# A change to a kernel

A Trainium2 kernel in raw Bass. Each change is traced through the code before it is run; then its result is given, and at the end why.

## The inputs

From the reference program:

~~~python
D_MODEL = 1024
BATCH = 1
SEQ = 256
DEPTH = 2
GRID_W = 64
NA_HEADS = 8
NA_HEAD_DIM = 64
NA_WIDTH = NA_HEADS * NA_HEAD_DIM
NA_KR_MAX = 8
NA_KW = 16
HY_WIDTH = 512
HY_SHORT = 3
HY_POS_BANDS = 16
HY_POS_DIM = 1 + 2 * HY_POS_BANDS
HY_FFN_HIDDEN = 64
HY_DECAY_TARGET = 1e-2
HY_FAST_PCT = 0.3
HY_SLOW_PCT = 1.5
HY_FILTER_SCALE = 0.03
N_BRANCHES = 2
IN_WIDTH = 3 * NA_WIDTH + 3 * HY_WIDTH + N_BRANCHES * D_MODEL
PEER_HEADS = 8
PEER_NKEYS = 128
PEER_N = PEER_NKEYS * PEER_NKEYS
PEER_DKEY = 256
PEER_TOPK = 16
PEER_CHUNK = 128
EPS = 1e-6
kernel_name = "hybrid_na_hyena_peer_encoder"
_drawn_inputs = setup_inputs
def setup_inputs(seed: int = 0) -> dict:
    key = jax.random.key(seed)
    ks = iter(jax.random.split(key, 32))
    def nrm(shape, scale):
        return jax.random.normal(next(ks), shape, jnp.float32) * scale
    return {
        "x": nrm((BATCH, SEQ, D_MODEL), 1.0),
        "norm1_g": 1.0 + nrm((DEPTH, D_MODEL), 0.02),
        "w_in": nrm((DEPTH, D_MODEL, IN_WIDTH), D_MODEL ** -0.5),
        "gate_b": nrm((DEPTH, N_BRANCHES, D_MODEL), 0.02),
        "na_q_g": 1.0 + nrm((DEPTH, NA_HEAD_DIM), 0.02),
        "na_k_g": 1.0 + nrm((DEPTH, NA_HEAD_DIM), 0.02),
        "na_rpb": nrm((DEPTH, NA_HEADS, 2 * NA_KR_MAX - 1, 2 * NA_KW - 1), 0.02),
        "hy_conv_w": nrm((DEPTH, HY_SHORT, 3 * HY_WIDTH), HY_SHORT ** -0.5),
        "hy_conv_b": nrm((DEPTH, 3 * HY_WIDTH), 0.02),
        "hy_w1": nrm((DEPTH, HY_POS_DIM, HY_FFN_HIDDEN), HY_POS_DIM ** -0.5),
        "hy_b1": nrm((DEPTH, HY_FFN_HIDDEN), 0.02),
        "hy_freq": 1.0 + nrm((DEPTH, HY_FFN_HIDDEN), 0.02),
        "hy_w2": nrm((DEPTH, HY_FFN_HIDDEN, HY_FFN_HIDDEN), HY_FFN_HIDDEN ** -0.5),
        "hy_b2": nrm((DEPTH, HY_FFN_HIDDEN), 0.02),
        "hy_w3": nrm((DEPTH, HY_FFN_HIDDEN, 2 * HY_WIDTH), HY_FILTER_SCALE * HY_FFN_HIDDEN ** -0.5),
        "hy_bias": nrm((DEPTH, HY_WIDTH), 1.0),
        "w_up_na": nrm((DEPTH, NA_WIDTH, D_MODEL), NA_WIDTH ** -0.5),
        "w_up_hy": nrm((DEPTH, HY_WIDTH, D_MODEL), HY_WIDTH ** -0.5),
        "w_out": nrm((DEPTH, D_MODEL, D_MODEL), D_MODEL ** -0.5),
        "norm2_g": 1.0 + nrm((DEPTH, D_MODEL), 0.02),
        "peer_wq": nrm((DEPTH, D_MODEL, PEER_HEADS * PEER_DKEY), D_MODEL ** -0.5),
        "peer_subkeys": nrm((DEPTH, PEER_HEADS, 2, PEER_NKEYS, PEER_DKEY // 2), (PEER_DKEY // 2) ** -0.5),
        "peer_u": nrm((DEPTH, PEER_N, D_MODEL), D_MODEL ** -0.5),
        "peer_v": nrm((DEPTH, PEER_N, D_MODEL), D_MODEL ** -0.5),
    }
def setup_inputs(seed=0):
    import zlib
    import numpy as np
    out = dict(_drawn_inputs(seed))
    spreads = {}
    factors = {'gate_b': 8.0,
     'na_q_g': 8.0,
     'na_k_g': 8.0,
     'na_rpb': 8.0,
     'hy_b1': 8.0,
     'hy_freq': 8.0,
     'hy_b2': 8.0,
     'norm2_g': 8.0,
     'peer_wq': 2.918,
     'peer_subkeys': 2.918,
     'peer_u': 3.248,
     'peer_v': 2.905}
    for name, (base, spread) in spreads.items():
        noise = np.random.default_rng([zlib.crc32(name.encode()), seed]).standard_normal(out[name].shape)
        drawn = base * np.exp(spread * noise) if base else spread * noise
        out[name] = __import__('jax').numpy.asarray(drawn.astype(out[name].dtype))
    for name, factor in factors.items():
        out[name] = (out[name] * factor).astype(out[name].dtype)
    return out
~~~

## The kernel

This version passes the check below. Parts that the changes do not touch are left out, as marked.

~~~python
import math
from contextlib import ExitStack
import numpy as np
import concourse.bass as bass
from concourse import mybir
from concourse.alu_op_type import AluOpType as ALU
P = 128
D = 1024
S = 256
DEPTH = 2
GRID_W = 64
ROWS = S // GRID_W
NH = 8
HD = 64
KR_MAX = 8
KW = 16
HW = 512
BANDS = 16
POS = 1 + 2 * BANDS
FFN = 64
PH = 8
NK = 128
TOPK = 16
EPS = 1e-6
KT = D // P
TT = S // P
RING = 4
HT = D // 2
T_QK, T_V, T_HY, T_GATE = 0, 8, 12, 24
T_UP, T_OUT, T_WQ, T_U = 40, 48, 56, 72
T_VT = T_U + NK
TILES = T_VT + NK
# ... lines 33 to 41 left out
TOK = 4
# ... lines 43 to 45 left out
C_G1, C_G2, C_GB, C_QG, C_KG, C_CW, C_CB = 0, 8, 16, 32, 33, 34, 70
N_COLS = 82
QUAD = P // 4
# ... lines 49 to 56 left out
VECTOR_HEAD = 8
# ... lines 58 to 63 left out
TABLE_SCALE = 2.0 ** 12
EXPERT_SCALE = 2.0 ** 8
ROW_SCALE = 2.0 ** 6
PRODUCT_SCALE = ROW_SCALE * TABLE_SCALE
MAGIC = 1.5 * 2.0 ** 23
TWO_PI_HI = 6.28125
# ... lines 70 to 76 stand in the diff
    return sum(not made_by_vector(t) for t in range(tile + 1))
class Signal:
    def __init__(self, sem, per_layer):
        self.sem, self.per_layer = sem, per_layer
    def at(self, layer, count):
        return layer * self.per_layer + count
def encoder_kernel(nc, x_in, stream, subkeys, cols, ffn_cols, w1_in, w2_in, w3_in, skip_in, rpb_in,
                   pos_in, dft_in, decay_in, spread_in, mask_in, mats_in, iota_in, out):
    ctx = ExitStack()
    with ctx:
# ... lines 87 to 90 left out
        def sig(name, per_layer):
            return Signal(sem(name), per_layer)
# ... lines 93 to 103 left out
        iota = sb("iota", [P, P])
        iota_k = sb("iota_k", [P, TOPK])
        eps_col = sb("eps_col", [P, 1])
        iota_t = sb("iota_t", [P, NK, 2], FP16)
        cols_sb = sb("cols_sb", [P, DEPTH, N_COLS])
        half_gate_b = sb("half_gate_b", [P, DEPTH, 16])
# ... lines 110 to 118 left out
        bank = [ctx.enter_context(nc.psum_tensor(f"bank{i}", [P, 512], F32)) for i in range(8)]
        identity, mean_all, by_head = mats[:, 0, :], mats[:, 1, :], mats[:, 2, :]
        experts = arena[:, :].rearrange("p (j t) -> p j t", t=S)
        def part(kb, *dims, dt=F32):
            n = int(np.prod(dims))
            v = arena[:, int(kb * 256):int(kb * 256) + n]
            if dt != F32:
                v = v.bitcast(dt)
            names = "abcd"[:len(dims)]
            if len(dims) > 1:
                sizes = {c: d for c, d in zip(names[1:], dims[1:])}
                v = v.rearrange(f"p ({' '.join(names)}) -> p {' '.join(names)}", **sizes)
            return v
# ... lines 132 to 135 left out
        raw_hi = [None, halves("raw_hi1", 49), halves("raw_hi2", 8)]
        raw_lo = [None, halves("raw_lo1", 24), halves("raw_lo2", 16)]
# ... lines 138 to 145 left out
        v_tok = part(32, TT, HW)
        prod = part(36, TT, 2, HW)
# ... lines 148 to 154 stand in the diff
        w2 = part(73.25, FFN)
        ffn_col = part(73.5, 4)
# ... lines 157 to 162 stand in the diff
        probs_T = part(101, 2, TT, S)
        dft = part(105, 4, TT, P)
# ... lines 165 to 167 left out
        pos = part(118, TT, P)
# ... lines 169 to 190 left out
        best_all = part(126, TT, PH * TOPK)
        expd = part(127, TT, PH * TOPK)
        slots = norm_tmp[:, :, :].rearrange("p a b -> p (a b)").rearrange("p (t c s) -> p t c s", t=TT, c=3)
        keys_ps = bank[4][:, 0:NK]
        iota_ps = bank[4][:, NK:NK + TOPK]
        index_ps = bank[4][:, S:2 * S].rearrange("p (h s k) -> p h s k", s=2, k=TOPK)
        second_ps = bank[5][:, 0:PH * TOPK].rearrange("p (h k) -> p h k", k=TOPK)
# ... lines 198 to 203 stand in the diff
        attn_ps = [bank[7][:, 0:S]] * (NH // 2 - 1) + [bank[2][:, S:2 * S]]
        delta = [bank[2], bank[3], bank[4], bank[5]]
# ... lines 206 to 217 left out
        iota_in_sbuf = sem("iota_in_sbuf")
        mats_loaded = sem("mats_loaded")
        x_loaded = [sem(f"x_loaded{b}") for b in range(KT // 2)]
        net_in = sig("net_in", 16 * 4)
# ... lines 222 to 236 left out
        tile_done = sig("tile_done", TILES)
# ... lines 238 to 241 left out
        gate_bias_ready = sem("gate_bias_ready")
# ... lines 243 to 249 left out
        h_made = sig("h_made", KT)
        h_hi_ready = sig("h_hi_ready", KT)
        h_ready = sig("h_ready", KT)
        ffn_done = sig("ffn_done", 2)
        arg_ready = sig("arg_ready", 2)
        sin_done = sig("sin_done", 2)
        tile_copied = sig("tile_copied", 36)
        q2_ready = sig("q2_ready", 2 * PH)
        v_ready = sig("v_ready", 2)
# ... lines 259 to 262 left out
        v_scale_ready = sig("v_scale_ready", 1)
# ... lines 264 to 274 left out
        probs_ready = sig("probs_ready", NH)
        pT_done = sig("pT_done", NH)
# ... lines 277 to 316 left out
        dve_chain = sem("dve_chain")
# ... lines 318 to 323 left out
        def _(sp):
            def load(n, slot):
                sp.dma_start(ring[:, slot, :], stream[bass.ds(n, 1), :, :].rearrange("a p n -> (a p) n")
                             ).then_inc(ring_full[slot].sem, 16)
            def refill(l, i, group, slot):
                tile = (group - 1) * RING + slot
                if group:
                    low_wait(sp, l, i, tile)
                else:
                    low_wait(sp, l - 1, i, TILES + tile)
                load(i * RING + (l * TILES + group * RING + slot), slot)
            def layer_loads(l):
                at = slice(l, l + 1)
                def small(signal, dst, src):
                    sp.dma_start(dst, src).then_inc(signal.sem, 16)
                def offsets(r):
                    qt, p0 = r // 2, (r % 2) * GRID_W
                    small(tables_in, bias[p0:p0 + GRID_W, qt, :, :].rearrange("c h s -> c (h s)"),
                          rpb_in[at, r, :, :, :, :].rearrange("a c h k n -> (a c) (h k n)"))
                if l:
                    sp.wait_ge(x_summed.sem, x_summed.at(l - 1, 1))
# ... lines 345 to 359 left out
                for slot in range(RING):
                    refill(l, 0, 2, slot)
                    if slot == 0:
                        small(table_in, dft, dft_in)
                    elif slot == 2:
                        small(tables_in, mask, mask_in)
                for r in range(ROWS):
                    for slot in (2 * (r % 2), 2 * (r % 2) + 1):
# ... lines 368 to 376 stand in the diff
            def load_x(b):
                two = slice(2 * b, 2 * b + 2)
                sp.dma_start(xT[:, two, :], x_in[:, two, :]).then_inc(x_loaded[b], 16)
            def load_half(tile, half):
                columns = slice(half * HT, (half + 1) * HT)
                sp.dma_start(ring[:, tile, columns], stream[tile:tile + 1, :, columns].rearrange("a p n -> (a p) n")
# ... lines 383 to 392 left out
            sp.dma_start(mats[:, :, :], mats_in).then_inc(mats_loaded, 16)
            load(3, 3)
            sp.dma_start(iota[:, :], iota_in).then_inc(iota_in_sbuf, 16)
# ... lines 396 to 400 left out
            def store(n, b, tokens):
                two = slice(2 * b, 2 * b + 2)
                sp.wait_ge(x_summed.sem, x_summed.at(DEPTH - 1, n))
                sp.dma_start(out[:, two, tokens], xT[:, two, tokens]).then_inc(stored, 16)
# ... lines 405 to 409 left out
            sp.wait_ge(stored, 16 * 6)
        @block.gpsimd
        def _(pool):
            def pool_low(l, i, tile):
                slot = tile % RING
                pool.wait_ge(ring_scaled.sem, ring_scaled.at(l, i * RING + scaled_by_scalar(tile)))
                pool.tensor_tensor(w_lo[:, slot, :], ring[:, slot, :], w_hi[:, slot, :], ALU.subtract
                                   ).then_inc(low_by_pool.sem, 1)
            def head_bias(l, h):
                if h == 0:
                    pool.wait_ge(tables_in.sem, tables_in.at(l, tables_in.per_layer))
                pool.tensor_tensor(bias[:, :, h, :], bias[:, :, h, :],
# ... lines 422 to 428 stand in the diff
                    for s in range(RING):
                        pool_low(l, i, T_U + s)
# ... lines 431 to 440 left out
        def _(act):
            steps = [0]
            def high_wait(l, i, tile):
                slot = ring_full[tile % RING]
                act.wait_ge(slot.sem, slot.at(l, i * 16 + 16 * (tile // RING + 1)))
                if tile >= RING:
                    act.wait_ge(tile_done.sem, tile_done.at(l, i * RING + (tile + 1 - RING)))
                elif l:
                    act.wait_ge(tile_done.sem, tile_done.at(l - 1, TILES + tile + 1 - RING))
            def high_part(l, i, tile):
                high_wait(l, i, tile)
                slot = tile % RING
                nc.scalar.activation(w_hi[:, slot, :], ring[:, slot, :], ACT.Copy, scale=TABLE_SCALE
                                     ).then_inc(hi_ready.sem, 1)
            def scale_tile(tile):
                slot = tile % RING
# ... lines 457 to 467 left out
            act.dma_start(cols_sb[:, :, :], cols).then_inc(cols_in, 16)
            def act_layer(l):
                n_split = [0]
                col = cols_sb[:, l, :]
# ... lines 472 to 476 left out
                def link(ins):
                    steps[0] += 1
                    ins.then_inc(act_chain, 1)
                    act.wait_ge(act_chain, steps[0])
# ... lines 481 to 486 left out
                def split_behind(tile):
                    assert n_split[0] == tile + RING
                    split_next()
                def raw_high(n, k, src):
                    gain = (C_G1, C_G2)[n - 1]
                    nc.scalar.activation(raw_hi[n][:, k, :], src, ACT.Copy,
                                         scale=col[:, gain + k:gain + k + 1]).then_inc(raw_hi_ready.sem, 1)
# ... lines 494 to 522 left out
                def norm_high(n, pairs):
                    for b in pairs:
                        act.wait_ge(h_made.sem, h_made.at(l, (n - 1) * (KT // 2) + b + 1))
                        nc.scalar.activation(act_hi[:, 2 * b:2 * b + 2, :].rearrange("p a t -> p (a t)"),
                                             h_ps[b % 2][:, :], ACT.Copy).then_inc(h_hi_ready.sem, 1)
# ... lines 528 to 559 left out
                for m in range(8):
# ... lines 561 to 564 left out
                    nc.scalar.activation(qk_sq[:, m, :], bank[m % 4][:, 0:S], ACT.Square, scale=1.0 / PRODUCT_SCALE
                                         ).then_inc(tile_copied.sem, 1)
                    split_behind(T_QK + m)
                    if 4 <= m <= 6:
                        norm_high(1, ((0,), (1, 2), (3,))[m - 4])
                def hyena_in(n):
                    if l == 0 and n == 0:
# ... lines 572 to 620 stand in the diff
                            link(last)
                    last.then_inc(exp_done.sem, 1)
                def keep_even(ri):
                    act.wait_ge(zf_done.sem, zf_done.at(l, 2 * ri + 1))
                    nc.scalar.activation(z_even[:, ri, :], bank[4 + 2 * ri][:, :], ACT.Copy
# ... lines 626 to 631 left out
                if l == 0:
                    act.wait_ge(gate_bias_ready, 1)
                for h in range(NH):
                    gate(2 * h)
                    act.wait_ge(pT_done.sem, pT_done.at(l, h + 1))
                    nc.scalar.activation(probs_T[:, h % 2, :, :], bank[6][:, :].rearrange(
                        "p (k q) -> p k q", k=TT), ACT.Copy).then_inc(pT_ready.sem, 1)
# ... lines 639 to 651 left out
                def merged_high(m):
                    act.wait_ge(merged_sum.sem, merged_sum.at(l, m + 1))
                    dst = act_hi[:, m, :] if m < 4 else merged_hi[:, m - 4, :]
                    nc.scalar.activation(dst, bank[m % 4][:, S:2 * S], ACT.Copy, scale=1.0 / TABLE_SCALE
                                         ).then_inc(merged_hi_ready.sem, 1)
                def mixed_high(ct):
                    act.wait_ge(mixed_made.sem, mixed_made.at(l, ct + 1))
                    nc.scalar.activation(act_hi[:, 4 + ct, :].rearrange("p (t e) -> p e t", e=TT),
                                         bank[4 + ct][:, 0:S].rearrange("p (e t) -> p e t", e=TT), ACT.Copy,
                                         scale=ROW_SCALE).then_inc(mixed_hi_ready.sem, 1)
# ... lines 662 to 689 left out
                for n in range(8):
                    tt, g = n // 4, n % 4
                    act.wait_ge(score_done.sem, score_done.at(l, n + 1))
                    nc.scalar.activation(s_all[:, tt, g * 512:(g + 1) * 512], bank[4 + g][:, :], ACT.Copy,
                                         scale=1.0 / PRODUCT_SCALE).then_inc(score_copied.sem, 1)
# ... lines 695 to 770 left out
        def _(dve):
# ... lines 772 to 775 left out
            def low_part(l, i, tile):
                slot = tile % RING
                dve.wait_ge(hi_ready.sem, hi_ready.at(l, i * RING + (tile + 1)))
                V.scalar_tensor_tensor(w_lo[:, slot, :], ring[:, slot, :], TABLE_SCALE, w_hi[:, slot, :],
                                       ALU.mult, ALU.subtract).then_inc(low_by_vector.sem, 1)
# ... lines 781 to 789 left out
            def dve_layer(l):
                col = cols_sb[:, min(l, DEPTH - 1), :]
                def link(ins):
                    count[0] += 1
                    ins.then_inc(dve_chain, 1)
                    dve.wait_ge(dve_chain, count[0])
# ... lines 796 to 818 left out
                def make_h(n, b):
                    gain = (C_G1, C_G2)[n - 1]
                    if b >= 2:
                        dve.wait_ge(h_ready.sem, h_ready.at(l, (n - 1) * (KT // 2) + b - 1))
# ... lines 823 to 826 left out
                    ins.then_inc(h_made.sem, 1)
                def h_low(n, b):
                    dve.wait_ge(h_hi_ready.sem, h_hi_ready.at(l, (n - 1) * (KT // 2) + b + 1))
                    two = slice(2 * b, 2 * b + 2)
                    V.tensor_tensor(act_lo[:, two, :].rearrange("p a t -> p (a t)"), h_ps[b % 2][:, :],
                                    act_hi[:, two, :].rearrange("p a t -> p (a t)"),
                                    ALU.subtract).then_inc(h_ready.sem, 1)
                def normalised(n, between):
                    make_h(n, 0)
                    make_h(n, 1)
                    between(0)
                    h_low(n, 0)
                    make_h(n, 2)
                    between(1)
                    h_low(n, 1)
                    make_h(n, 3)
                    between(2)
                    h_low(n, 2)
                    between(3)
                    h_low(n, 3)
                def attention_parts(p):
                    dve.wait_ge(pv_done.sem, pv_done.at(l, p + 1))
                    link(V.tensor_scalar(attn_hi[:, p, :], attn_ps[p], 1.0 / TABLE_SCALE, None, ALU.mult))
                    V.scalar_tensor_tensor(attn_lo[:, p, :], attn_ps[p], 1.0 / TABLE_SCALE, attn_hi[:, p, :],
# ... lines 851 to 863 stand in the diff
                    V.tensor_scalar(v_out[:, 1, :], bank[5][:, :], 1.0 / (EXPERT_SCALE * TABLE_SCALE), None, ALU.mult
                                    ).then_inc(sum_by_dve.sem, 1)
                def x_pair(b):
                    return xT[:, 2 * b:2 * b + 2, :].rearrange("p a t -> p (a t)")
                def add_delta(b, dst):
                    dve.wait_ge(delta_done.sem, delta_done.at(l - 1, b + 1))
                    V.tensor_tensor(dst, delta[b][:, :], x_pair(b), ALU.add).then_inc(x_summed.sem, 1)
# ... lines 871 to 875 left out
                if l == DEPTH:
# ... lines 877 to 879 left out
                    for tt in range(TT):
                        for b in (2, 3):
# ... lines 882 to 885 left out
                            dst = xT[:, 2 * b:2 * b + 2, tt * P:(tt + 1) * P]
                            V.tensor_tensor(dst, last_turned(tt, b), dst, ALU.add).then_inc(x_summed.sem, 1)
# ... lines 888 to 917 left out
                for tile in range(RING, VECTOR_HEAD - 1):
                    low_part(l, 0, tile)
                inverse_rms(1)
                low_part(l, 0, VECTOR_HEAD - 1)
                link(V.reciprocal(v_rms[:, 1, :], v_rms[:, 0, :]))
                link(V.scalar_tensor_tensor(v_tmp_ps, v_ms_ps, EPS, v_rms[:, 1, :], ALU.add, ALU.mult))
# ... lines 924 to 933 stand in the diff
                                           ALU.mult, ALU.add).then_inc(taps_added.sem, 1)
                def normalise_qk(n):
                    dve.wait_ge(spread_done.sem, spread_done.at(l, n + 1))
                    gain = C_QG if n < 2 else C_KG
                    V.scalar_tensor_tensor(qk_n[:, 2 * n:2 * n + 2, :].rearrange("p a t -> p (a t)"),
# ... lines 939 to 952 stand in the diff
                                ).then_inc(qk_var_ready.sem, 1)
                dve.wait_ge(qk_root.sem, qk_root.at(l, 1))
# ... lines 955 to 969 stand in the diff
                                ).then_inc(dft_lo_ready.sem, 1)
                conv(2)
                conv(3)
# ... lines 973 to 986 left out
                conv(4)
                conv(5)
                for ri in range(2):
                    dve.wait_ge(even_kept.sem, even_kept.at(l, ri + 1))
                    dve.wait_ge(spec_done.sem, spec_done.at(l, 2 * ri + 2))
                    even, odd = even_part[:, ri, :], bank[5 + 2 * ri][:, :]
# ... lines 993 to 998 stand in the diff
                    link(V.scalar_tensor_tensor(scores[:, h % 2, :, :],
                                                bank[4 + h % 2][:, :].rearrange("p (a t) -> p a t", a=TT),
                                                HD ** -0.5, bias[:, :, h, :], ALU.mult, ALU.add))
                    V.tensor_reduce(soft[:, h % 2, 0, :], scores[:, h % 2, :, :], AX, ALU.max, negate=True
# ... lines 1003 to 1011 stand in the diff
                    ins.then_inc(probs_ready.sem, 1)
                conv(6)
                conv(7)
                head_scores(0)
# ... lines 1016 to 1021 stand in the diff
                    if p:
                        attention_parts(p - 1)
                    normalise_probs(2 * p + 1)
# ... lines 1025 to 1037 stand in the diff
                                    ).then_inc(z_lo_ready.sem, 1)
                def mixed_halves(ri):
# ... lines 1040 to 1042 left out
                    link(V.tensor_tensor(first, z_even[:, ri, :], second, ALU.add))
# ... lines 1044 to 1068 left out
                def up_product(m):
                    if m % 2:
                        dve.wait_ge(tile_done.sem, tile_done.at(l, T_UP + m // 2 + 1))
                    else:
                        dve.wait_ge(up_half.sem, up_half.at(l, m // 2 + 1))
                def gated_attention(m):
                    up_product(m)
                    V.scalar_tensor_tensor(merged[:, m, :], gates[:, m, :], 1.0, bank[m % 4][:, 0:S],
                                           ALU.add, ALU.mult).then_inc(up_used.sem, 1)
# ... lines 1078 to 1301 left out
        def _(pe):
            T = nc.tensor
            def pe_layer(l):
# ... lines 1305 to 1320 left out
                def contract(out_, i, tile, wait=None, parts=(act_hi, act_lo)):
                    hi, lo = parts
                    high_ready(i, tile)
                    for k in range(KT):
                        if wait is not None:
                            wait(k)
                        for moving in (hi, lo):
                            T.matmul(out_, weights(w_hi, tile, k), moving[:, k, :], start=(k == 0 and moving is hi),
                                     stop=False, skip_group_check=True)
                    parts_ready(i, tile)
                    for k in range(KT):
                        ins = T.matmul(out_, weights(w_lo, tile, k), hi[:, k, :], start=False, stop=(k == KT - 1),
                                       skip_group_check=True)
                    return ins
                def trunk_part(n):
                    def wait(k):
                        pe.wait_ge(raw_ready.sem, raw_ready.at(l, (n - 1) * KT + k + 1))
                    return wait
# ... lines 1339 to 1347 stand in the diff
                        if l:
                            pe.wait_ge(x_kept.sem, x_kept.at(l - 1, 4))
                        for tt in range(TT):
                            T.matmul(v_ms_ps[:, tt:tt + 1], norm_tmp[:, 1, tt * P:(tt + 1) * P],
                                     mean_all[:, 0:1], start=True, stop=True, skip_group_check=True)
                    T.matmul(bank[4][:, 0:S], mean_all, norm_tmp[:, 1, :], start=True, stop=True,
# ... lines 1354 to 1356 left out
                def spread_scales():
                    for i in range(2):
                        for j in range(4):
                            rows = slice(j * QUAD, (j + 1) * QUAD)
# ... lines 1361 to 1364 left out
                def first_parts(tile, half, high):
                    if l or half:
                        (high_ready if high else parts_ready)(0, tile)
                    else:
                        pe.wait_ge((head_hi if high else head_lo)[tile], 1)
# ... lines 1370 to 1380 left out
                def first_second_halves():
# ... lines 1382 to 1400 left out
                    for tile in range(HEAD):
                        for k in ks[2:]:
                            ins = row_parts(tile, w_hi, raw_lo[1], k, raw_ready)
                        ins.then_inc(tile_done.sem, 1)
                def first_low_rows(tile, half):
# ... lines 1406 to 1409 left out
                    if half:
                        ins.then_inc(tile_done.sem, 1)
# ... lines 1412 to 1430 left out
                for m in range(HEAD, 8):
                    if m < 4 and l:
                        pe.wait_ge(x_kept.sem, x_kept.at(l - 1, m - 1))
# ... lines 1434 to 1481 stand in the diff
                for n in range(4):
                    sd, e = n // TT, n % TT
# ... lines 1484 to 1490 stand in the diff
                    T.matmul(out_, dft_lo[:, ri, e, :], hi, start=False, stop=False)
                    return T.matmul(out_, dft_hi[:, ri, e, :], lo, start=False, stop=True)
# ... lines 1493 to 1497 left out
                def head_pair(p):
                    if p:
                        pe.wait_ge(scores_ready.sem, scores_ready.at(l, 2 * p))
                    for qt in range(TT):
                        for j in range(2):
                            rows = slice(j * HD, (j + 1) * HD)
                            ins = T.matmul(bank[4 + j][:, qt * S:(qt + 1) * S], qk_n[rows, p, qt * P:(qt + 1) * P],
# ... lines 1505 to 1515 stand in the diff
                    pe.wait_ge(z_ready.sem, z_ready.at(l, 1))
                    pe.wait_ge(scores_ready.sem, scores_ready.at(l, NH))
                    for tt in range(TT):
                        for ct in range(4):
                            ins = T.transpose(bank[4 + tt][:, ct * P:(ct + 1) * P],
# ... lines 1521 to 1526 left out
                for h in range(NH):
                    project(T_GATE + 2 * h, 20 + 2 * h)
                    pe.wait_ge(probs_ready.sem, probs_ready.at(l, h + 1))
# ... lines 1530 to 1535 left out
                    ins.then_inc(pT_done.sem, 1)
# ... lines 1537 to 1556 left out
                def up(n, wait=None):
                    for j in (0, 1):
# ... lines 1559 to 1564 left out
                        for k in range(4):
                            if wait is not None:
                                wait(k)
                            first, parts = (0, (attn_hi, attn_lo)) if n < 4 else (4, (act_hi, act_lo))
# ... lines 1569 to 1760 left out
    pos = np.concatenate([t, np.cos(f * w), -np.sin(f * w)], axis=-1).astype(f32)
# ... lines 1762 to 1783 left out
    iota = np.tile(np.arange(P, dtype=f32), (P, 1))
# ... lines 1785 to 1842 left out
~~~

## The check

Each version is built for the chip and then run in the instruction-level simulator with its race detector on. The run must end, and the outputs must be finite and agree with the reference within bounds. A version can fail by a data race, a semaphore race, a deadlock, NaN or inf, wrong values, a read of memory that it has not written, or a refusal by the build. The simulator fills memory that was never written with NaN and refuses most reads of bytes that still belong to an earlier tile. The race detector takes semaphore waits and drains, with what follows from them, as order. Queue order serves between TensorE's matmuls and transposes, except in the row-tile case below; on another engine it does not order a compute instruction's write after an earlier compute instruction's read, whatever the distance. It also counts as data races, when nothing orders them, two engines on one PSUM bank and 32-partition quadrant, reads included; two matmuls from different row tiles of one tiling mode into one bank and quadrant; and two Pool instructions in which different Q7 cores both read or both write the same 16 partitions, the cores being counted from each operand's start partition. A wait on an engine's compute instruction covers its earlier compute instructions. Most reads of SBUF or PSUM bytes last written under another tensor's name are refused, padding included.

## Change 1, to the kernel above

~~~diff
--- before.py
+++ after.py
@@ -70,7 +70,7 @@
 TWO_PI_LO = 2.0 * math.pi - TWO_PI_HI
 PI_BELOW = 3.1415925
 def made_by_vector(tile):
-    return tile < VECTOR_HEAD or tile >= T_VT
+    return tile < VECTOR_HEAD or tile >= T_VT or (T_GATE <= tile < T_UP and tile % 2 == 1)
 def lows_by_engine(tile):
     return sum(made_by_vector(t) == made_by_vector(tile) for t in range(tile + 1))
 def scaled_by_scalar(tile):
@@ -148,7 +148,7 @@
         z_even = part(44, 2, HW)
         u = part(49, 12, S)
         gates = part(61, 16, S)
-        h1, h2, arg, turns = part(61, P), part(62, P), part(63, P), part(64, P)
+        h1, h2, arg = part(61, P), part(62, P), part(63, P)
         w3 = part(65, 2, HW)
         w3_sd = part(69, 2, HW)
         w1 = part(73, FFN)
@@ -157,6 +157,7 @@
         bias = part(77, TT, NH, S)
         scores = part(93, 2, TT, S)
         probs = part(97, 2, TT, S)
+        exp_ps = [bank[n][:, S:2 * S] for n in range(4)]
         qk_tmp = part(93, 3, S)
         spread = part(97, 2, P)
         even_part = part(69, 2, HW)
@@ -198,6 +199,7 @@
         second_of_ps = bank[5][:, P:2 * P]
         weight_ps = bank[4][:, S:S + WEIGHT_PARTS * P]
         v_out = part(8, 4, 512)
+        net_ps, angle, turns = bank[3][:, S:S + P], bank[2][:, S:S + P], bank[2][:, S + P:2 * S]
         ms_ps, rms_ps = bank[4][:, 0:S], bank[4][:, S:2 * S]
         v_ms_ps, v_tmp_ps = bank[5][:, 0:TT], bank[5][:, TT:2 * TT]
         h_ps = [bank[6], bank[7]]
@@ -368,9 +370,12 @@
                         refill(l, 0, 3 + r // 2, slot)
                         if slot % 2 == 0:
                             offsets(r)
-                with sp.Fori(0, T_VT // RING + 1 - 5) as i:
+                for group in range(5, T_UP // RING + 1):
                     for slot in range(RING):
-                        refill(l, i, 5, slot)
+                        refill(l, 0, group, slot)
+                with sp.Fori(0, (T_VT - T_UP) // RING) as i:
+                    for slot in range(RING):
+                        refill(l, i, T_UP // RING + 1, slot)
                 with sp.Fori(0, GROUPS - 1 - T_VT // RING) as i:
                     for slot in range(RING):
                         refill(l, i, T_VT // RING + 1, slot)
@@ -422,7 +427,8 @@
                                    mask.unsqueeze(1).to_broadcast([P, TT, S]), ALU.add).then_inc(bias_ready.sem, 1)
             def pool_layer(l):
                 for tile in range(VECTOR_HEAD, T_U):
-                    pool_low(l, 0, tile)
+                    if not made_by_vector(tile):
+                        pool_low(l, 0, tile)
                     if MASK_AT <= tile < MASK_AT + NH:
                         head_bias(l, tile - MASK_AT)
                 with pool.Fori(0, NK // RING) as i:
@@ -572,49 +578,53 @@
                         act.wait_ge(taps_scaled, 1)
                     tile_wait(T_HY + n)
                     middle, shift = C_CW + 3 * n + 1, C_CB + n
-                    nc.scalar.activation(u[:, n, :], bank[n % 4][:, 0:S], ACT.Identity, scale=col[:, middle:middle + 1],
+                    nc.scalar.activation(u[:, n, :], bank[(n + 2) % 4][:, 0:S], ACT.Identity, scale=col[:, middle:middle + 1],
                                          bias=col[:, shift:shift + 1]).then_inc(tile_copied.sem, 1)
                     split_behind(T_HY + n)
                 def sine(n, dst):
                     act.wait_ge(arg_ready.sem, arg_ready.at(l, n))
-                    nc.scalar.activation(dst, arg, ACT.Sin).then_inc(sin_done.sem, 1)
+                    nc.scalar.activation(dst, angle, ACT.Sin).then_inc(sin_done.sem, 1)
                 split_behind(T_V)
                 split_behind(T_V + 1)
+                split_behind(T_V + 2)
                 act.wait_ge(qk_var_ready.sem, qk_var_ready.at(l, 1))
                 root(qk_tmp, rms_ps, P, qk_root.sem)
                 sine(1, h1)
-                split_behind(T_V + 2)
                 split_behind(T_V + 3)
                 act.wait_ge(v_scale_ready.sem, v_scale_ready.at(l, 1))
                 for tt in range(TT):
-                    nc.scalar.activation(v_tok[:, tt, :], bank[6 + tt][:, :], ACT.Copy,
+                    nc.scalar.activation(v_tok[:, tt, :], bank[tt][:, :], ACT.Copy,
                                          scale=v_rms[:, 2, tt:tt + 1]).then_inc(v_ready.sem, 1)
+                for n in range(2):
+                    hyena_in(n)
                 sine(2, h2)
                 act.wait_ge(table_in.sem, table_in.at(l, table_in.per_layer))
                 nc.scalar.activation(dft_hi, dft[:, 0:2, :, :], ACT.Copy).then_inc(dft_hi_ready.sem, 1)
-                for n in range(4):
+                for n in range(2, 5):
                     hyena_in(n)
                 for n in range(4):
                     act.wait_ge(filters_ready.sem, filters_ready.at(l, n + 1))
                     nc.scalar.activation(filters_hi[:, n, :], filters[:, n // TT, n % TT, :], ACT.Copy
                                          ).then_inc(filters_hi_ready.sem, 1)
-                for n in range(4, 7):
+                for n in range(5, 8):
                     hyena_in(n)
                 for ri in range(2):
                     act.wait_ge(spec_done.sem, spec_done.at(l, 2 * ri + 1))
                     nc.scalar.activation(even_part[:, ri, :], bank[4 + 2 * ri][:, :], ACT.Copy
                                          ).then_inc(even_kept.sem, 1)
-                for n in range(7, 10):
+                for n in range(8, 10):
                     hyena_in(n)
                 def gate(m):
                     tile_wait(T_GATE + m)
-                    nc.scalar.activation(gates[:, m, :], bank[m % 4][:, 0:S], ACT.Tanh, scale=0.5 / PRODUCT_SCALE,
+                    nc.scalar.activation(gates[:, m, :], bank[(m + 2) % 4][:, 0:S], ACT.Tanh, scale=0.5 / PRODUCT_SCALE,
                                          bias=half_gate_b[:, l, m:m + 1]).then_inc(tile_copied.sem, 1)
                     split_behind(T_GATE + m)
                 def head_exp(h):
                     act.wait_ge(scores_ready.sem, scores_ready.at(l, h + 1))
+                    if h >= 2:
+                        act.wait_ge(probs_ready.sem, probs_ready.at(l, h - 1))
                     for qt in range(TT):
-                        last = nc.scalar.activation(probs[:, h % 2, qt, :], scores[:, h % 2, qt, :], ACT.Exp,
+                        last = nc.scalar.activation(exp_ps[2 * (h % 2) + qt], scores[:, h % 2, qt, :], ACT.Exp,
                                                     bias=soft[:, h % 2, 0, qt:qt + 1],
                                                     accum_out=soft[:, h % 2, 1, qt:qt + 1])
                         if qt == 0:
@@ -851,13 +861,13 @@
                                            ALU.mult, ALU.subtract).then_inc(attn_ready.sem, 1)
                 def sine_argument(n, b):
                     dve.wait_ge(ffn_done.sem, ffn_done.at(l, n))
-                    link(V.tensor_scalar(arg, bank[5][:, 0:P], ffn_col[:, b:b + 1], ffn_col[:, 1:2],
+                    link(V.tensor_scalar(arg, net_ps, ffn_col[:, b:b + 1], ffn_col[:, 1:2],
                                          ALU.add, ALU.mult))
                     link(V.tensor_scalar(turns, arg, 1.0 / (2.0 * math.pi), MAGIC, ALU.mult, ALU.add))
                     link(V.tensor_scalar(turns, turns, MAGIC, None, ALU.subtract))
                     link(V.scalar_tensor_tensor(arg, turns, -TWO_PI_HI, arg, ALU.mult, ALU.add))
                     link(V.scalar_tensor_tensor(arg, turns, -TWO_PI_LO, arg, ALU.mult, ALU.add))
-                    V.tensor_scalar(arg, arg, PI_BELOW, -PI_BELOW, ALU.min, ALU.max
+                    V.tensor_scalar(angle, arg, PI_BELOW, -PI_BELOW, ALU.min, ALU.max
                                     ).then_inc(arg_ready.sem, 1)
                 def sum_copy():
                     dve.wait_ge(v_sum.sem, v_sum.at(l - 1, 1))
@@ -924,10 +934,14 @@
                 link(V.scalar_tensor_tensor(v_tmp_ps, v_tmp_ps, -0.5, v_rms[:, 1, :], ALU.mult, ALU.mult))
                 V.scalar_tensor_tensor(v_rms[:, 2, :], v_tmp_ps, 1.5, v_rms[:, 1, :], ALU.add, ALU.mult
                                        ).then_inc(v_scale_ready.sem, 1)
-                normalised(1, lambda s: None)
+                def first_sine(s):
+                    if s == 1:
+                        dve.wait_ge(net_in.sem, net_in.at(l, net_in.per_layer))
+                        sine_argument(1, 0)
+                normalised(1, first_sine)
                 def conv(n):
                     dve.wait_ge(tile_copied.sem, tile_copied.at(l, 8 + n + 1))
-                    w, rows = C_CW + 3 * n, bank[n % 4]
+                    w, rows = C_CW + 3 * n, bank[(n + 2) % 4]
                     link(V.scalar_tensor_tensor(u[:, n, 1:S], rows[:, 0:S - 1], col[:, w:w + 1], u[:, n, 1:S],
                                                 ALU.mult, ALU.add))
                     V.scalar_tensor_tensor(u[:, n, 0:S - 1], rows[:, 1:S], col[:, w + 2:w + 3], u[:, n, 0:S - 1],
@@ -939,14 +953,6 @@
                                            qk_raw[:, 2 * n:2 * n + 2, :].rearrange("p a t -> p (a t)"),
                                            col[:, gain:gain + 1], bank[4 + n][:, :], ALU.mult, ALU.mult
                                            ).then_inc(qk_ready.sem, 1)
-                if l == 0:
-                    dve.wait_ge(iota_in_sbuf, 16)
-                    V.tensor_copy(iota_k[:, :], iota[:, 0:TOPK])
-                    V.tensor_copy(iota_t[:, :, :], iota[:, :].unsqueeze(2).to_broadcast([P, NK, 2]))
-                    V.tensor_scalar(half_gate_b[:, :, :], cols_sb[:, :, C_GB:C_GB + 16], 0.5, None, ALU.mult
-                                    ).then_inc(gate_bias_ready, 1)
-                dve.wait_ge(net_in.sem, net_in.at(l, net_in.per_layer))
-                sine_argument(1, 0)
                 dve.wait_ge(ss_done.sem, ss_done.at(l, 1))
                 link(V.tensor_tensor(rms_ps, ms_ps, norm_tmp[:, 2, :], ALU.mult))
                 V.tensor_tensor(rms_ps, rms_ps, norm_tmp[:, 2, :], ALU.mult
@@ -955,15 +961,15 @@
                 link(refine(qk_tmp, rms_ps, ms_ps, ms_ps, P))
                 V.tensor_tensor(qk_tmp[:, 2, :], ms_ps, norm_tmp[:, 2, :], ALU.mult
                                 ).then_inc(qk_scale_ready.sem, 1)
-                dve.wait_ge(sin_done.sem, sin_done.at(l, 1))
-                sine_argument(2, 2)
                 dve.wait_ge(taps_in.sem, taps_in.at(l, taps_in.per_layer))
                 V.tensor_tensor(w3_sd[:, 0, :], w3[:, 0, :], w3[:, 1, :], ALU.add)
                 V.tensor_tensor(w3_sd[:, 1, :], w3[:, 0, :], w3[:, 1, :], ALU.subtract
                                 ).then_inc(w3_ready.sem, 1)
+                dve.wait_ge(sin_done.sem, sin_done.at(l, 1))
+                sine_argument(2, 2)
+                conv(0)
                 for n in range(4):
                     normalise_qk(n)
-                conv(0)
                 conv(1)
                 dve.wait_ge(dft_hi_ready.sem, dft_hi_ready.at(l, 1))
                 V.tensor_tensor(dft_lo, dft[:, 0:2, :, :], dft_hi.bitcast(F32), ALU.subtract
@@ -993,6 +999,12 @@
                     V.tensor_tensor(spectrum[:, ri, 0, :], even, odd, ALU.add)
                     first, second = (odd, even) if ri else (even, odd)
                     V.tensor_tensor(spectrum[:, ri, 1, :], first, second, ALU.subtract).then_inc(spec_ready.sem, 1)
+                if l == 0:
+                    dve.wait_ge(iota_in_sbuf, 16)
+                    V.tensor_copy(iota_k[:, :], iota[:, 0:TOPK])
+                    V.tensor_copy(iota_t[:, :, :], iota[:, :].unsqueeze(2).to_broadcast([P, NK, 2]))
+                    V.tensor_scalar(half_gate_b[:, :, :], cols_sb[:, :, C_GB:C_GB + 16], 0.5, None, ALU.mult
+                                    ).then_inc(gate_bias_ready, 1)
                 def head_scores(h):
                     dve.wait_ge(scores_done.sem, scores_done.at(l, h + 1))
                     dve.wait_ge(bias_ready.sem, bias_ready.at(l, h + 1))
@@ -1003,9 +1015,11 @@
                                     ).then_inc(scores_ready.sem, 1)
                 def normalise_probs(h):
                     dve.wait_ge(exp_done.sem, exp_done.at(l, h + 1))
+                    if h >= 2:
+                        dve.wait_ge(pT_done.sem, pT_done.at(l, h - 1))
                     link(V.reciprocal(soft[:, h % 2, 2, :], soft[:, h % 2, 1, :]))
                     for qt in range(TT):
-                        ins = V.tensor_scalar(probs[:, h % 2, qt, :], probs[:, h % 2, qt, :],
+                        ins = V.tensor_scalar(probs[:, h % 2, qt, :], exp_ps[2 * (h % 2) + qt],
                                               soft[:, h % 2, 2, qt:qt + 1], None, ALU.mult)
                         if qt == 0:
                             link(ins)
@@ -1016,6 +1030,7 @@
                 head_scores(1)
                 conv(8)
                 conv(9)
+                low_part(l, 0, T_GATE + 1)
                 conv(10)
                 normalise_probs(0)
                 for p in range(NH // 2):
@@ -1025,13 +1040,16 @@
                     if p + 1 < NH // 2:
                         if p == 0:
                             conv(11)
+                            low_part(l, 0, T_GATE + 3)
                         head_scores(2 * p + 2)
                         head_scores(2 * p + 3)
                         if p == 0:
                             dve.wait_ge(taps_added.sem, taps_added.at(l, 12))
                             V.tensor_tensor(zT[:, :, :], u[:, 4:8, :], u[:, 8:12, :], ALU.mult
                                             ).then_inc(z_ready.sem, 1)
+                        low_part(l, 0, T_GATE + 4 * p + 5)
                         normalise_probs(2 * p + 2)
+                        low_part(l, 0, T_GATE + 4 * p + 7)
                 for tt in range(TT):
                     dve.wait_ge(z_hi_ready.sem, z_hi_ready.at(l, tt + 1))
                     V.tensor_tensor(z_lo[:, tt, :], bank[4 + tt][:, :], z_hi[:, tt, :].bitcast(F32), ALU.subtract
@@ -1339,9 +1357,14 @@
                 def project(tile, m, wait=None, parts=(act_hi, act_lo)):
                     if 12 <= m < 24:
                         pe.wait_ge(taps_added.sem, taps_added.at(l, m - 11))
+                    elif 10 <= m < 12:
+                        pe.wait_ge(v_ready.sem, v_ready.at(l, m - 9))
+                    elif 8 <= m < 10:
+                        pe.wait_ge(tile_copied.sem, tile_copied.at(l, m - 1))
                     elif m >= 4:
                         pe.wait_ge(tile_copied.sem, tile_copied.at(l, m - 3))
-                    contract(bank[m % 4][:, 0:S], 0, tile, wait=wait, parts=parts).then_inc(tile_done.sem, 1)
+                    at = bank[(m if m < 8 else m + 2) % 4][:, 0:S]
+                    contract(at, 0, tile, wait=wait, parts=parts).then_inc(tile_done.sem, 1)
                 def mean_square(n):
                     pe.wait_ge(sum_ready.sem, sum_ready.at(l, n))
                     if n == 1:
@@ -1434,48 +1457,45 @@
                     if m == 7:
                         pe.wait_ge(net_in.sem, net_in.at(l, net_in.per_layer))
                     project(T_QK + m, m, first_mean if m == 4 else None, raw_parts(1))
-                pe.wait_ge(v_scale_ready.sem, v_scale_ready.at(l, 1))
                 for e in range(TT):
-                    ins = T.matmul(bank[5][e * FFN:(e + 1) * FFN, 0:P], w1[0:POS, :], pos[0:POS, e, :],
+                    ins = T.matmul(net_ps[e * FFN:(e + 1) * FFN, :], w1[0:POS, :], pos[0:POS, e, :],
                                    start=True, stop=True)
                 ins.then_inc(ffn_done.sem, 1)
+                pe.wait_ge(tile_copied.sem, tile_copied.at(l, 6))
                 for n in range(4):
-                    if n == 1:
+                    if n == 3:
                         pe.wait_ge(tile_copied.sem, tile_copied.at(l, 8))
+                        pe.wait_ge(v_scale_ready.sem, v_scale_ready.at(l, 1))
                         for i in range(2):
                             for j in range(4):
                                 ins = T.matmul(bank[4][j * QUAD:(j + 1) * QUAD, 0:S], head_columns(i),
                                                qk_sq[:, 2 * j + i, :], start=(i == 0), stop=(i == 1))
                         ins.then_inc(ss_done.sem, 1)
-                    if n == 0:
-                        pe.wait_ge(h_ready.sem, h_ready.at(l, KT // 2))
                     parts_ready(0, T_V + n)
                     for half in range(2):
                         k, columns = 2 * n + half, slice(half * HT, (half + 1) * HT)
                         high, low = (w_[:, (T_V + n) % RING, columns] for w_ in (w_hi, w_lo))
                         for tt in range(TT):
                             tokens = slice(tt * P, (tt + 1) * P)
-                            T.matmul(bank[6 + tt][:, :], raw_hi[1][:, k, tokens], high, start=(k == 0), stop=False)
-                            T.matmul(bank[6 + tt][:, :], raw_hi[1][:, k, tokens], low, start=False, stop=False)
-                            ins = T.matmul(bank[6 + tt][:, :], raw_lo[1][:, k, tokens], high, start=False,
+                            T.matmul(bank[tt][:, :], raw_hi[1][:, k, tokens], high, start=(k == 0), stop=False)
+                            T.matmul(bank[tt][:, :], raw_hi[1][:, k, tokens], low, start=False, stop=False)
+                            ins = T.matmul(bank[tt][:, :], raw_lo[1][:, k, tokens], high, start=False,
                                            stop=(k == KT - 1))
                     ins.then_inc(tile_done.sem, 1)
-                    if n == 3:
-                        pe.wait_ge(arg_ready.sem, arg_ready.at(l, 1))
-                        pe.wait_ge(sin_done.sem, sin_done.at(l, 1))
-                        for e in range(TT):
-                            rows = slice(e * FFN, (e + 1) * FFN)
-                            ins = T.matmul(bank[5][rows, 0:P], w2[rows, :], h1[rows, :], start=True, stop=True)
-                        ins.then_inc(ffn_done.sem, 1)
+                pe.wait_ge(h_ready.sem, h_ready.at(l, KT // 2))
                 project(T_HY, 8)
                 project(T_HY + 1, 9)
+                pe.wait_ge(arg_ready.sem, arg_ready.at(l, 1))
+                pe.wait_ge(sin_done.sem, sin_done.at(l, 1))
+                for e in range(TT):
+                    rows = slice(e * FFN, (e + 1) * FFN)
+                    ins = T.matmul(net_ps[rows, :], w2[rows, :], h1[rows, :], start=True, stop=True)
+                ins.then_inc(ffn_done.sem, 1)
                 pe.wait_ge(qk_scale_ready.sem, qk_scale_ready.at(l, 1))
-                pe.wait_ge(arg_ready.sem, arg_ready.at(l, 2))
-                pe.wait_ge(v_ready.sem, v_ready.at(l, 2))
                 pe.wait_ge(taps_in.sem, taps_in.at(l, taps_in.per_layer))
                 spread_scales()
-                project(T_HY + 2, 10)
-                project(T_HY + 3, 11)
+                for n in range(2, 5):
+                    project(T_HY + n, 8 + n)
                 pe.wait_ge(sin_done.sem, sin_done.at(l, 2))
                 pe.wait_ge(w3_ready.sem, w3_ready.at(l, 1))
                 pe.wait_ge(qk_ready.sem, qk_ready.at(l, 4))
@@ -1484,7 +1504,7 @@
                     rows = slice(e * FFN, (e + 1) * FFN)
                     T.matmul(bank[4 + n][:, :], h2[rows, :], w3_sd[rows, sd, :], start=True, stop=True
                              ).then_inc(taps_done.sem, 1)
-                for n in range(4, 7):
+                for n in range(5, 8):
                     project(T_HY + n, 8 + n)
                 def transformed(out_, ri, e, hi, lo):
                     T.matmul(out_, dft_hi[:, ri, e, :], hi, start=True, stop=False)
@@ -1505,11 +1525,10 @@
                                            qk_n[rows, 4 + p, :], start=True, stop=True)
                             if qt:
                                 ins.then_inc(scores_done.sem, 1)
-                project(T_HY + 7, 15)
                 project(T_HY + 8, 16)
+                project(T_HY + 9, 17)
                 pe.wait_ge(spec_ready.sem, spec_ready.at(l, 2))
                 head_pair(0)
-                project(T_HY + 9, 17)
                 project(T_HY + 10, 18)
                 project(T_HY + 11, 19)
                 def turn_mixed():
~~~

### Trace

1. The diff, hunk by hunk:
   - `made_by_vector` adds the odd tiles 25..39.
   - `turns` leaves the arena. `exp_ps` is added: the upper halves of banks 0-3.
   - `net_ps` is bank 3 columns 256:384. `angle` and `turns` are bank 2 columns 256:384 and 384:512.
   - SP refills are regrouped, and Pool skips vector-made tiles.
   - ACT: hyena and gate banks become `(n + 2) % 4`, Sin reads `angle`, the V copies read banks 0 and 1, and Exp writes `exp_ps`.
   - DVE: the first sine moves into `normalised(1, ...)`. `conv` uses `(n + 2) % 4`. The iota block moves. `normalise_probs` reads `exp_ps`. There are eight new `low_part` calls.
   - PE: `project` gets a bank shift and new waits. The net matmuls go to `net_ps`, V to banks 0 and 1, and the order is changed.

2. Do the low parts match the new predicate? The calls are T_GATE+1 and +3, then 4p+5 and 4p+7 for p = 0, 1, 2. That gives 1, 3, 5, 7, 9, 11, 13, 15: tiles 25, 27, ..., 39, each once and in rising order. Pool skips exactly those. Tile 25 reuses slot 1. Its high part is split behind tile 21 after a wait for `tile_done` 22, so `hi_ready` also covers the old `w_lo[1]` readers. This closes.

3. SP groups. Before, one loop covered groups 5 through T_VT // RING = 200/4 = 50. Now the static range is 5..10, and the Fori has (200-40)/4 = 40 trips from group 11, which ends at group 50. The same tiles are loaded. With group 11, `low_wait` concerns tiles 40 and up, which are Pool's in a uniform run. Closed.

4. Bank rotation in `project`. m = 7 uses bank 3, m = 8 uses (10)%4 = 2, m = 9 bank 3, m = 10 bank 0, m = 11 bank 1, m = 12 bank 2. m = 8 waits `tile_copied` 7 (tile 6, bank 2), and m = 9 waits 8 (tile 7, bank 3). m = 10 and 11 wait `v_ready` 1 and 2, the ACT reads of banks 0 and 1. m = 12 waits `taps_added` 1, which is conv(0) on bank 2. The last, m = 35, takes bank 1 and waits `tile_copied` 32, tile m = 31 in bank 1. The lower halves are in order.

5. V in banks 0 and 1. The first V matmul follows `pe.wait_ge(tile_copied.sem, tile_copied.at(l, 6))`, which covers the ACT reads of m = 4 (bank 0) and m = 5 (bank 1). This closes too.

6. What orders the first net matmuls? PE runs `project(T_QK + 7, 7, ...)`, which writes bank 3 columns 0:256 and increments `tile_done` to 8. The next PE instruction shown is `T.matmul(net_ps[e * FFN:(e + 1) * FFN, :], w1[0:POS, :], ...)`, which writes bank 3 columns 256:384 on partitions 0-63, then 64-127. The removed `v_scale_ready` wait stood before it, and no wait stands there now. The `net_in` wait is before project 7 and concerns loads only.

7. Who else is on bank 3 then? ACT runs `nc.scalar.activation(qk_sq[:, m, :], bank[m % 4][:, 0:S], ACT.Square, ...)` with m = 7, reading bank 3 columns 0:256 on all partitions. It can start once tile 7 is done and increments `tile_copied` to 8.
   - The PE waits for `tile_copied` come later: value 6 after the net matmuls, and value 8 only at V's n == 3.
   - The latest wait inside project 7 is `tile_copied.at(l, 4)`, which releases m = 3 from bank 3. It says nothing about the read of m = 7.
   - The ACT read and the PE write are therefore unordered on one bank and every quadrant. The Trainium skill's PSUM page states that a TensorE write against a ScalarE read of one bank × quadrant collides even at disjoint columns.
   - Lines 561-564 are left out. An ACT wait on `ffn_done` there would be needed to close this, and none is printed.

8. Does the DVE add to this? `sine_argument(1, 0)` waits `ffn_done` 1 and reads `net_ps` in bank 3. The ACT read of m = 7 waits on the tile alone. `h_low(1, 0)` only implies that ACT passed m = 4. So the DVE read and ACT read of bank 3 can also overlap, and the check counts reads against reads. The writes of `turns` in bank 2 are possible while the ACT Square of m = 6 reads bank 2 columns 0:256, because `ffn_done` implies only that PE has finished. That is a third candidate, although `h_hi_ready` already covers m = 4.

9. Exp in PSUM. `exp_ps[0]` and `exp_ps[1]` sit in banks 0 and 1. PE writes m = 18 to bank 0 with `taps_added` 7 as its wait, and conv(10) reads bank 0 on the DVE. The position of `head_exp(0)` is in left-out lines.
   - Placed before `hyena_in(10)`, the Exp write of bank 0 has no order against PE's project 18.
   - Placed after it, the write has no order against conv(10), since Exp waits only `scores_ready` 1, given before conv(8).
   - The later heads could fit the rotation: Exp(1) uses banks 2 and 3 after gates 0 and 1, and `probs_ready` precedes gate 2h+1 in PE. The first head still has no closing line in the printed text.

10. Is there a cycle in the new DVE order? low_part(29) needs the split behind gate 1, whose tile 25 was made earlier. low_part(31) needs gate 3, whose tile 27 was made before `head_scores(2)`. The last, tile 39, needs gate 11 and tile 35. The `pT_done` wait of h = 2 asks for the transposes of head 0 only. No cycle shows in the printed lines.

11. Operands. `net_ps`, `angle` and `turns` are fp32 in PSUM, used by PE, DVE and ACT only. Each DVE instruction has at most one PSUM tensor input: `turns` is in PSUM and `arg` in SBUF. All of them are written before being read.

12. Weighing. The unordered pair of step 7 needs no unusual schedule: the end of project 7 releases the ACT read while the queue goes straight into the same bank. It occurs in layer 0, before the Exp pair of step 9. The forecast is a PSUM bank conflict between the net matmul and the Square of tile 7, reported as a data race.

Verdict before the run: it fails with a data race (chance of passing: 6 in 100).

### Result

The version failed with a data race.

~~~text
PsumBankConflict: PSUM bank conflict (core 0): DVE WRITE(bank2) and the earlier Activation READ(bank2) both use PSUM bank 2, partitions 0-31, and nothing orders them: the earlier instruction is Activation instruction #48 and engine DVE is only synchronized with Activation instructions through #40.
Prior Instruction I-968 : ACT Activation out=[dt.float32@arena_set+5632:[[32768, 128], [1, 256]]] in=[dt.float32@bank2_set:[[512, 128], [1, 256]], 0, 0.000003814697265625, 0] func=ActivationFunctionType.Square  update:S[tile_copied]++1
Current Instruction I-2863 : DVE TensorScalarPtr wait:S[dve_chain]>=9 out=[dt.float32@bank2_set+384:[[512, 128], [1, 128]]] in=[dt.float32@arena_set+16128:[[32768, 128], [1, 128]], 0.15915494309189535, 12582912] op0=AluOpType.mult reverse0=False op1=AluOpType.add reverse1=False apply_transpose=False is_tensor_scalar_addr=False is_scalar_tensor_tensor=False is_tensor_tensor_scan=False negate_second_output=False  update:S[dve_chain]++1
~~~

## Trying a fix

Step 8 names this pair: I-2863 writes `turns` in bank 2, I-968 is a Square reading bank 2, likely `m == 6`, and DVE knows Activation only through #40. The repair is to put `tile_copied` 7 before the sine and close the other reads on shared banks likewise.

~~~diff
--- before.py
+++ after.py
@@ -625,5 +625,6 @@
                         act.wait_ge(probs_ready.sem, probs_ready.at(l, h - 1))
                     for qt in range(TT):
-                        last = nc.scalar.activation(exp_ps[2 * (h % 2) + qt], scores[:, h % 2, qt, :], ACT.Exp,
+                        dst = exp_ps[2 * (h % 2) + qt] if h else probs[:, 0, qt, :]
+                        last = nc.scalar.activation(dst, scores[:, h % 2, qt, :], ACT.Exp,
                                                     bias=soft[:, h % 2, 0, qt:qt + 1],
                                                     accum_out=soft[:, h % 2, 1, qt:qt + 1])
@@ -938,4 +939,5 @@
                     if s == 1:
                         dve.wait_ge(net_in.sem, net_in.at(l, net_in.per_layer))
+                        dve.wait_ge(tile_copied.sem, tile_copied.at(l, 7))
                         sine_argument(1, 0)
                 normalised(1, first_sine)
@@ -968,4 +970,5 @@
                 dve.wait_ge(sin_done.sem, sin_done.at(l, 1))
                 sine_argument(2, 2)
+                dve.wait_ge(sin_done.sem, sin_done.at(l, 2))
                 conv(0)
                 for n in range(4):
@@ -1020,5 +1023,6 @@
                     link(V.reciprocal(soft[:, h % 2, 2, :], soft[:, h % 2, 1, :]))
                     for qt in range(TT):
-                        ins = V.tensor_scalar(probs[:, h % 2, qt, :], exp_ps[2 * (h % 2) + qt],
+                        src = exp_ps[2 * (h % 2) + qt] if h else probs[:, 0, qt, :]
+                        ins = V.tensor_scalar(probs[:, h % 2, qt, :], src,
                                               soft[:, h % 2, 2, qt:qt + 1], None, ALU.mult)
                         if qt == 0:
@@ -1484,8 +1488,9 @@
                     ins.then_inc(tile_done.sem, 1)
                 pe.wait_ge(h_ready.sem, h_ready.at(l, KT // 2))
+                pe.wait_ge(sin_done.sem, sin_done.at(l, 1))
                 project(T_HY, 8)
                 project(T_HY + 1, 9)
                 pe.wait_ge(arg_ready.sem, arg_ready.at(l, 1))
-                pe.wait_ge(sin_done.sem, sin_done.at(l, 1))
+                pe.wait_ge(tile_copied.sem, tile_copied.at(l, 10))
                 for e in range(TT):
                     rows = slice(e * FFN, (e + 1) * FFN)
@@ -1495,7 +1500,8 @@
                 pe.wait_ge(taps_in.sem, taps_in.at(l, taps_in.per_layer))
                 spread_scales()
-                for n in range(2, 5):
+                for n in range(2, 4):
                     project(T_HY + n, 8 + n)
                 pe.wait_ge(sin_done.sem, sin_done.at(l, 2))
+                project(T_HY + 4, 12)
                 pe.wait_ge(w3_ready.sem, w3_ready.at(l, 1))
                 pe.wait_ge(qk_ready.sem, qk_ready.at(l, 4))
@@ -1575,4 +1581,5 @@
                     ins.then_inc(pv_done.sem, 1)
                 def up(n, wait=None):
+                    pe.wait_ge(tile_copied.sem, tile_copied.at(l, 36))
                     for j in (0, 1):
                         m = 2 * n + j
~~~

Square 6 needs only `h_made` 3, given before the sine, so the wait ends. Square 7 follows `h_made` 4, which closes step 7's pair. The added waits order both Sin reads, the second net write and `conv(0)`. Head 0's Exp returns to SBUF because `conv(10)` may still read bank 0. The wait in `up` covers the shifted last gates. The placement of later `head_exp` calls is left out and remains the main risk. Chance of passing: 66 in 100.

The patched version failed with a data race.

~~~text
PsumBankConflict: PSUM bank conflict (core 0): Activation WRITE(bank2) and the earlier PE WRITE(bank2) both use PSUM bank 2, partitions 0-31, and nothing orders them: the earlier instruction is PE instruction #612 and engine Activation is only synchronized with PE instructions through #588. Two engines may not access one 2048-byte PSUM bank within the same 32-partition quadrant at the same time, reads included and whether or not their bytes overlap (here partitions 0-127 on PE and 0-127 on Activation): the bank is one single-ported RAM per partition and the hardware does not arbitrate. On trn2 the NEFF runs to completion and NRT reports TRAINIUM_NC_ERROR_TYPE_PSUM_COLLISION (NRT_EXEC_COMPLETED_WITH_ERR, code 1004), a colliding read can return corrupted data and a colliding Activation or DVE write is mostly dropped; measured for every pairing of a PE write, an Activation read or write and a DVE read or write in one block, clean across quadrants and across banks. Order the two with a semaphore wait, or put them on different banks. (neuron-cc's scheduler fences such pairs, in a pass con
~~~

### A second try, on top of the first

The first fault is gone, and the new message shows where the patch fell short: only head 0's Exp had left PSUM. The only printed Activation write to bank 2 in the attention phase is an odd head's Exp to `exp_ps[2]`. PE #612 is most likely the end of gate 0's product: `(20 + 2) % 4` is bank 2, and a product issues 24 matmuls, exactly the gap from #588. So `head_exp(1)` likely precedes `gate(0)`, and its `scores_ready` and the product's `taps_added` 9 order neither against the other. The change's line that sends Exp to `exp_ps` is the fault. An added wait would rest on calls left out, and later heads meet the same rotation. A repair must take every Exp off the rotating banks. Restoring `probs` does so; the other hunks stay. The message is cut at its end.

~~~diff
--- before.py
+++ after.py
@@ -158,5 +158,4 @@
         scores = part(93, 2, TT, S)
         probs = part(97, 2, TT, S)
-        exp_ps = [bank[n][:, S:2 * S] for n in range(4)]
         qk_tmp = part(93, 3, S)
         spread = part(97, 2, P)
@@ -625,6 +624,5 @@
                         act.wait_ge(probs_ready.sem, probs_ready.at(l, h - 1))
                     for qt in range(TT):
-                        dst = exp_ps[2 * (h % 2) + qt] if h else probs[:, 0, qt, :]
-                        last = nc.scalar.activation(dst, scores[:, h % 2, qt, :], ACT.Exp,
+                        last = nc.scalar.activation(probs[:, h % 2, qt, :], scores[:, h % 2, qt, :], ACT.Exp,
                                                     bias=soft[:, h % 2, 0, qt:qt + 1],
                                                     accum_out=soft[:, h % 2, 1, qt:qt + 1])
@@ -1023,6 +1021,5 @@
                     link(V.reciprocal(soft[:, h % 2, 2, :], soft[:, h % 2, 1, :]))
                     for qt in range(TT):
-                        src = exp_ps[2 * (h % 2) + qt] if h else probs[:, 0, qt, :]
-                        ins = V.tensor_scalar(probs[:, h % 2, qt, :], src,
+                        ins = V.tensor_scalar(probs[:, h % 2, qt, :], probs[:, h % 2, qt, :],
                                               soft[:, h % 2, 2, qt:qt + 1], None, ALU.mult)
                         if qt == 0:
~~~

Exp and its normalising read now touch SBUF only, as in the passing kernel, so neither can meet a product on banks 0 to 3 wherever the calls stand. The waits for `probs_ready` and `pT_done` stay and ask only for heads already finished. The run had come past both sines and the early convolutions. The remaining risk is the shifted gate banks against the attention and up products, in left-out lines, and layer 1. Chance of passing: 77 in 100.

The patched version passed the check.

The pass confirms the repaired order in the simulator; the patched version was not run on a chip. It cures both faults but gives up the `exp_ps` hunk. "must take every Exp off the rotating banks" is false: waits that order each Exp against the other engines' accesses to its bank would also serve. The placement of `head_exp` and the need for the wait in `up` were guessed at left-out lines, and no run tested that wait alone.

## Why change 1 failed

By the check's text, two engines on one PSUM bank and quadrant need an order, whichever columns they touch. Before the change `turns` and Exp's output lay in SBUF, and the net matmuls used bank 5 behind `v_scale_ready`.

A chip would be harmed when the accesses overlap. The Trainium skill's PSUM page measures collisions even at disjoint columns: the colliding read mostly gets wrong data, and an Exp write colliding with a matmul is mostly dropped.

The trace in hindsight. The forecast was right. The wrong cause carried it: step 7's pair is ordered. The real pair is in step 8, ranked only as "a third candidate".

Step 7 is false at "It can start once tile 7 is done", at "The ACT read and the PE write are therefore unordered" and at "An ACT wait on `ffn_done` there would be needed to close this". Step 12 repeats the error at "the end of project 7 releases the ACT read" and names the wrong pair in its forecast. The Square of m = 7 follows `norm_high(1, (3,))`, which waits for `h_made` 4. DVE posts that in `make_h(1, 3)`, after `between(1)` and its `ffn_done` wait, hence after the net matmuls.

Step 8 is false at "The ACT read of m = 7 waits on the tile alone" and at "can also overlap": the DVE read of bank 3 precedes `h_made` 4 too.

Step 9 was right to distrust Exp in PSUM, but not to clear the later heads with "could fit the rotation": the first try's run reported an Activation write of bank 2 unordered against PE. The last patch moved only the Exps out of PSUM and passed, so that write was an Exp, and only an odd head's Exp writes bank 2. Its pair for head 0 was not run, since that Exp had already returned to SBUF.

The trace also passes over the Sin reads of `angle` in bank 2. Nothing printed ordered them against `project(T_HY, 8)`, `project(T_HY + 4, 12)` or `conv(0)`. It passes over the second sine as well: nothing printed ordered the second net matmuls against the read of bank 3 in `hyena_in(1)`, or the second writes of `turns` against the read of bank 2 in `hyena_in(0)`. The first try's wait for `tile_copied` 10 orders both.

To carry over. When scratch moves into the unused half of a PSUM bank, check each of its writes and reads against every access that another engine makes to that bank in the same quadrants. Follow waits through a third engine before calling a pair open or closed, as `h_made` shows here.
